# A change to a kernel

A Trainium2 kernel in raw Bass. Each change is traced through the code before it is run; then its result is given, and at the end why.

## The inputs

From the reference program:

~~~python
D_MODEL = 2048
BATCH = 1
SEQ = 256
DEPTH = 1
CHUNK = 64
EPS = 1e-6
A_HEADS = 8
A_DK = 128
A_DV = 128
A_CONV = 4
A_QK = A_HEADS * A_DK
A_V = A_HEADS * A_DV
B_HEADS = 4
B_DK = 128
B_DV = 256
B_GATE_RANK = 16
B_GATE_NORM = 16.0
B_QK = B_HEADS * B_DK
B_V = B_HEADS * B_DV
N_GROUPS = 4
EXP_PER_GROUP = 8
N_EXPERTS = N_GROUPS * EXP_PER_GROUP
TOPK_IN_GROUP = 2
D_FF_EXPERT = 512
ROW_BLOCK = 128
IN_SPLITS = (A_QK, A_QK, A_V, A_V, A_HEADS, A_HEADS,
             B_QK, B_QK, B_V, B_V, B_GATE_RANK, D_MODEL, D_MODEL)
IN_COLS = 2 * A_QK + 2 * A_V + 2 * A_HEADS + 2 * B_QK + 2 * B_V + B_GATE_RANK + 2 * D_MODEL
kernel_name = "hybrid_gdn_gla_hiermoe_block"
_drawn_inputs = setup_inputs
def setup_inputs(seed: int = 0) -> dict:
    key = jax.random.key(seed)
    ks = jax.random.split(key, 24)
    L, D = DEPTH, D_MODEL
    nrm = jax.random.normal
    dt = jnp.exp(jax.random.uniform(ks[4], (L, A_HEADS)) * (jnp.log(0.1) - jnp.log(0.001)) + jnp.log(0.001))
    return {
        "x": nrm(ks[0], (BATCH, SEQ, D), jnp.float32),
        "norm_mix": 1.0 + 0.01 * nrm(ks[1], (L, D)),
        "w_in": nrm(ks[2], (L, D, IN_COLS)) * D ** -0.5,
        "conv_a": nrm(ks[3], (L, A_CONV, 2 * A_QK + A_V)) * A_CONV ** -0.5,
        "a_log": jnp.log(jax.random.uniform(ks[5], (L, A_HEADS), minval=1.0, maxval=16.0)),
        "dt_bias": dt + jnp.log(-jnp.expm1(-dt)),
        "a_norm": 1.0 + 0.01 * nrm(ks[6], (L, A_DV)),
        "w_gk2": nrm(ks[7], (L, B_GATE_RANK, B_QK)) * B_GATE_RANK ** -0.5,
        "b_gk": 0.1 * nrm(ks[8], (L, B_QK)),
        "b_norm": 1.0 + 0.01 * nrm(ks[9], (L, B_DV)),
        "w_oa": nrm(ks[10], (L, A_V, D)) * A_V ** -0.5,
        "w_ob": nrm(ks[11], (L, B_V, D)) * B_V ** -0.5,
        "w_out": nrm(ks[12], (L, D, D)) * D ** -0.5,
        "norm_ffn": 1.0 + 0.01 * nrm(ks[13], (L, D)),
        "w_rg": nrm(ks[14], (L, D, N_GROUPS)) * D ** -0.5,
        "b_rg": 0.01 * nrm(ks[15], (L, N_GROUPS)),
        "w_re": nrm(ks[16], (L, D, N_GROUPS, EXP_PER_GROUP)) * D ** -0.5,
        "b_re": 0.01 * nrm(ks[17], (L, N_GROUPS, EXP_PER_GROUP)),
        "w1": nrm(ks[18], (L, N_EXPERTS, D, D_FF_EXPERT)) * D ** -0.5,
        "w3": nrm(ks[19], (L, N_EXPERTS, D, D_FF_EXPERT)) * D ** -0.5,
        "w2": nrm(ks[20], (L, N_EXPERTS, D_FF_EXPERT, D)) * D_FF_EXPERT ** -0.5,
        "norm_final": 1.0 + 0.01 * nrm(ks[21], (D,)),
    }
def setup_inputs(seed=0):
    import zlib
    import numpy as np
    out = dict(_drawn_inputs(seed))
    spreads = {}
    factors = {'norm_mix': 3.005,
     'a_norm': 8.0,
     'b_norm': 4.419,
     'norm_ffn': 3.853,
     'b_rg': 64.0,
     'b_re': 39.336,
     'norm_final': 30.522}
    for name, (base, spread) in spreads.items():
        noise = np.random.default_rng([zlib.crc32(name.encode()), seed]).standard_normal(out[name].shape)
        drawn = base * np.exp(spread * noise) if base else spread * noise
        out[name] = __import__('jax').numpy.asarray(drawn.astype(out[name].dtype))
    for name, factor in factors.items():
        out[name] = (out[name] * factor).astype(out[name].dtype)
    return out
~~~

## The kernel

This version passes the check below. Parts that the changes do not touch are left out, as marked.

~~~python
from contextlib import ExitStack
import concourse.bass as bass
from concourse import mybir
F32 = mybir.dt.float32
F32R = mybir.dt.float32r
I32 = mybir.dt.int32
ALU = mybir.AluOpType
ACT = mybir.ActivationFunctionType
AX = mybir.AxisListType
P = 128
D = 2048
SEQ = 256
NM = SEQ // P
KT = D // P
CB = 512
NC = D // CB
HT = KT // 2
SLOT = HT * CB
CT = 4
CHUNK = CT * CB
HALF = D // 2
BCH = KT // CT
EPS = 1e-6
A_HEADS, A_D, TAPS = 8, 128, 4
B_HEADS, B_DK, B_DV, RANK = 4, 128, 256, 16
GATE_NORM = 16.0
GH = 4
NG = A_HEADS // GH
GU = GH * NM
QSCALE = float(A_D) ** -0.5
AQ = A_HEADS * A_D
BQK, BV = B_HEADS * B_DK, B_HEADS * B_DV
C_AQ, C_AK, C_AV, C_AZ = 0, AQ, 2 * AQ, 3 * AQ
C_BETA = 4 * AQ
C_BQ = C_BETA + 2 * A_HEADS
C_BK = C_BQ + BQK
C_BV = C_BK + BQK
C_BG = C_BV + BV
C_LR = C_BG + BV
C_MA = C_LR + RANK
C_MB = C_MA + D
NSM = 2 * A_HEADS + RANK
LEVELS = [1 << i for i in range(7)]
GROUPS, EPG = 4, 8
NE = GROUPS * EPG
FF = 512
FT = FF // P
CAP = 64
PAIRS = NE // 2
NEG = -3.0e38
SMALL = 16 * 12
PRE = 2
BLOCKS = ([("gla", i, C_BQ + CB * i) for i in (2, 3, 0, 1, 4, 5)]
          + [("gdn0", i, c) for i, c in enumerate((C_AQ, C_AK, C_AV, C_AZ))]
          + [("gdn1", i, c + CB) for i, c in enumerate((C_AQ, C_AK, C_AV))]
          + [("gateB", i, C_MB + CB * i) for i in range(PRE)]
          + [("gdn1", 3, C_AZ + CB)]
          + [("gateA", i, C_MA + CB * i) for i in range(NC)])
def by_channel(b):
    which, i, _ = BLOCKS[b]
    return (which == "gla" and i < 2) or (which in ("gdn0", "gdn1") and i < 3)
def evicted(b):
    same = sum(by_channel(c) == by_channel(b) for c in range(b + 1))
    return ("zT" if by_channel(b) else "z"), same
Z_BLOCKS = sum(not by_channel(b) for b in range(len(BLOCKS)))
RING_A = 4
NSPLIT = 3
RAW_M = 3
RING_M = 8
MS = 2 * CT * CB
PER_PAIR = 12
UNROLL = 2
EARLY_SLOTS = 5
GLA_STEPS = (["rbc", "small", "cw", "smallT", "blrT", "gc", "gkT", "lv_eye"]
             + [f"lv{b}" for b in LEVELS] + ["kd", "bS", "bo0", "bo1", "obT0", "obT1"])
GDN_STEPS = (["gcb", "ssq", "ktok", "vtok", "khT", "A", "PT", "Y1"]
             + [f"{w}{b}" for b in LEVELS[1:] for w in ("Tt", "Y", "dU") if b > 2 or w != "Tt"]
             + ["u0", "wT", "S", "v1", "oi", "o", "oaT"])
STEPS = GLA_STEPS + [f"{s}.{g}" for g in range(NG) for s in GDN_STEPS]
FIRST_BLOCKS = 2
SPAN_BLOCKS = [7, 4 + PRE, 1 + NC]
SPANS = [
    {"small": 1, "smallT": 0, "cw": 1, "blrT": 2, "gc": 1, "gkT": 6, "lv_eye": 2, "lv1": 2, "lv2": 1,
     "lv4": 2, "lv8": 1, "lv16": 2, "lv32": 1, "lv64": 2, "kd": 1, "bo1": 3},
] + [
    {f"{k}.0": v for k, v in
     {"gcb": 9, "ssq": 2, "vtok": 1, "khT": 1, "PT": 1, "dU2": 1, "dU4": 1, "dU8": 1, "dU16": 1, "dU32": 1,
      "dU64": 1, "Y1": 1, "o": 3}.items()},
    {f"{k}.1": v for k, v in
     {"gcb": 8, "ssq": 1, "vtok": 1, "khT": 1, "PT": 0, "dU2": 1, "dU4": 1, "dU8": 1, "dU16": 1, "dU32": 1,
      "dU64": 1, "Y1": 1, "o": 2}.items()},
]
def fillers():
    out = {s: [] for s in STEPS}
    q = FIRST_BLOCKS * BCH
    for span, blocks in zip(SPANS, SPAN_BLOCKS):
        assert sum(span.values()) == blocks * BCH, span
        for s in STEPS:
            n = span.get(s, 0)
            out[s] = out[s] + list(range(q, q + n))
            q += n
    assert q == len(BLOCKS) * BCH
    return out
FILL = fillers()
def build(nc, x, norm_mix, w_in, conv_a, a_log, dt_bias, a_norm, w_gk2, b_gk, b_norm, w_oa, w_ob, w_out,
          norm_ffn, w_rg, b_rg, w_re, b_re, w1, w3, w2, norm_final, y):
    x_v = x[0].rearrange("(m p) d -> p m d", p=P)
    y_v = y[0].rearrange("(m p) d -> p m d", p=P)
    win_v = w_in[0].rearrange("(p k) n -> p k n", k=KT)
    wout_v = w_out[0].rearrange("(k p) n -> p k n", p=P)
    woa_v = w_oa[0].rearrange("(k p) n -> p k n", p=P)
    wob_v = w_ob[0].rearrange("(k p) n -> p k n", p=P)
    w1_v = w1[0].rearrange("e (p k) f -> e p (k f)", k=KT)
    w3_v = w3[0].rearrange("e (p k) f -> e p (k f)", k=KT)
    w2_v = w2[0].rearrange("e (p t) n -> e p (t n)", t=FT)
    w2_h = w2[0].rearrange("e (p t) n -> e p t n", t=FT)
    with ExitStack() as ctx:
        semaphores = {}
        def sem(name):
            if name not in semaphores:
                semaphores[name] = ctx.enter_context(nc.semaphore(name))
            return semaphores[name]
        FREE = 53200
        ARENA = nc.sbuf_base + (-nc.sbuf_base) % 32
        arena = ctx.enter_context(nc.sbuf_tensor("arena", [P, FREE], F32))
        rounds_i = ctx.enter_context(nc.sbuf_tensor("rounds_i", [P, 2], I32))
        def cut(at, size):
            return arena[:, at:at + size], at + size
        def split_tensor(name, at, size):
            t = nc.alloc_sbuf_tensor_at(name, [P, size], F32R, offset=ARENA + 4 * at)
            return t[:, :]
        H0 = 0
        hTh = split_tensor("hT_hi", H0, KT * SEQ).rearrange("p (k t) -> p k t", k=KT)
        H1 = H0 + KT * SEQ
        hTl = split_tensor("hT_lo", H1, KT * SEQ).rearrange("p (k t) -> p k t", k=KT)
        OAB = H1 + KT * SEQ
        oaT_f, at = cut(OAB, A_HEADS * SEQ)
        obT_f, at = cut(at, A_HEADS * SEQ)
        oaT = oaT_f.rearrange("p (k t) -> p k t", k=A_HEADS)
        obT = obT_f.rearrange("p (k t) -> p k t", k=A_HEADS)
        RM = at
        MIX = 6 * NM * CB + 12840 + 4 * NM * CB
        RA = RM + MIX
        ringA, at = cut(RA, RING_A * CHUNK)
        ringA = ringA.rearrange("p (s n) -> p s n", s=RING_A)
        w_hi, w_lo = [], []
        SPLIT0 = RA + RAW_M * CHUNK
        for i in range(RING_A):
            w_lo.append(split_tensor(f"w_lo{i}", RA + i * CHUNK, CHUNK))
        for i in range(NSPLIT):
            w_hi.append(split_tensor(f"w_hi{i}", at, CHUNK))
# ... lines 152 to 158 stand in the diff
        ident, at = cut(at, P)
        upT, at = cut(at, P)
        ones, at = cut(at, P)
        iota, at = cut(at, CAP)
        identc, at = cut(at, P // 2)
        MASKS = at
        mask = {}
        for b in LEVELS:
            mask[b], at = cut(at, P)
        wsm, at = cut(at, KT * (GROUPS + NE))
        cw, at = cut(at, 3 * A_HEADS * TAPS)
        zs, at = cut(at, NM * NSM)
        nmix, at = cut(at, KT)
        nffn, at = cut(at, KT)
        anorm, at = cut(at, 1)
        bnorm, at = cut(at, 2)
        bgk, at = cut(at, B_HEADS)
        alog, at = cut(at, A_HEADS)
        dtb, at = cut(at, A_HEADS)
        half16 = NM * A_HEADS
        beta, at = cut(at, half16)
        gdec, at = cut(at, half16)
        xa, at = cut(at, half16)
        na, at = cut(at, half16)
        gcol, at = cut(at, half16)
        gdif, at = cut(at, half16)
        eg, at = cut(at, half16)
        ekd, at = cut(at, half16)
        bhalf, at = cut(at, half16)
        beg, at = cut(at, half16)
        ss1, at = cut(at, NM)
        rstd, at = cut(at, NM)
        rstdh, at = cut(at, NM)
        ssqk, at = cut(at, 16)
        rqk, at = cut(at, 16)
        rms, at = cut(at, 16)
        rmf, at = cut(at, 16)
        pw, at = cut(at, 16)
        ss2, at = cut(at, NM)
        rstd2, at = cut(at, NM)
        nfft, at = cut(at, KT)
        ssp, at = cut(at, NM * NC)
        bias, at = cut(at, GROUPS + NE)
        rbc, at = cut(at, SEQ)
        rbcq, at = cut(at, SEQ)
        rdiag, at = cut(at, NM * P)
        brg, bre = bias[:, 0:GROUPS], bias[:, GROUPS:GROUPS + NE]
        assert at <= FREE, at
        zs3 = zs.rearrange("p (m c) -> p m c", m=NM)
        def mh(t):
            return t.rearrange("p (m h) -> p m h", m=NM)
        at = RM
        Z1_AT = at
        Z1, at = cut(at, 6 * NM * CB)
        TEMPS = at
        LAST = RM + MIX - 4 * NM * CB
        Z0, _ = cut(LAST, 4 * NM * CB)
        xs0 = Z0.rearrange("p (m d) -> p m d", m=NM)
        gateA = xs0
        names = {}
        def temps(base, sizes):
            at = base
            for n, s in sizes:
                names[n], at = cut(at, s)
# ... lines 223 to 231 left out
        convw = arena[0:TAPS, TEMPS:TEMPS + 3 * AQ]
# ... lines 233 to 242 left out
        at = RM + EARLY_SLOTS * MS
# ... lines 244 to 247 left out
        sqs, at = cut(at, CB)
        assert at <= RA, (at, RA)
        h2, _ = cut(H1, NM * D)
        h2 = h2.rearrange("p (m k c) -> p m k c", m=NM, k=KT)
        at = SPLIT0
        xeT, at = cut(at, KT * P)
        xeT = xeT.rearrange("p (k s) -> p k s", k=KT)
# ... lines 255 to 259 left out
        aT, at = cut(at, FT * P)
        hid, at = cut(at, FF)
# ... lines 262 to 265 left out
        sel, at = cut(at, NM * P)
        pos, at = cut(at, NM * NE)
        Wt, at = cut(at, NM * NE)
        Mt, at = cut(at, NM * NE)
        assert at <= consts, (at, consts)
        selg, at = cut(RM + (EARLY_SLOTS + 2) * MS, NM * P)
        assert at <= SPLIT0, (at, SPLIT0)
        nfin, junk = ringM[0][:, 0:D], ringM[1]
        xn = ringM[2][:, 0:NM * HALF].rearrange("p (m n) -> p m n", m=NM)
        at = MASKS
# ... lines 276 to 285 left out
        small_w = [split_tensor(f"small_{n}", TEMPS + 9216 + KT * NSM * i, KT * NSM) for i, n in enumerate(("hi", "lo"))]
        o_hi = [split_tensor(f"o{b}_hi", TEMPS + 4096 * i, 2048) for i, b in enumerate("ab")]
        o_lo = [split_tensor(f"o{b}_lo", TEMPS + 4096 * i + 2048, 2048) for i, b in enumerate("ab")]
        MRG = TEMPS + 8192
        tb = arena[:, MRG:MRG + NM * CB].rearrange("p (m n) -> p m n", m=NM)
        tyb = arena[:, MRG + 1024:MRG + 2048].rearrange("p (m n) -> p m n", m=NM)
# ... lines 292 to 296 left out
        def drained(step):
            base, _, g = step.partition(".")
# ... lines 299 to 314 left out
        def wait(eng, what):
            eng.wait_ge(sem(what[0]), what[1])
# ... lines 317 to 329 left out
        block = ctx.enter_context(nc.Block())
        CH_MIX = BCH * len(BLOCKS)
        MERGE, at_chunk = [], CH_MIX
        for c in list(range(PRE, NC)) + list(range(PRE)):
            a_at = at_chunk + (BCH if c >= PRE else 0)
            b_at = a_at + A_HEADS // CT
            at_chunk = b_at + A_HEADS // CT
            MERGE.append((c, a_at, b_at, at_chunk))
        CH_MERGE = at_chunk
        CHUNKS = CH_MERGE + BCH * NC
        def chunks_before(i):
            return FIRST_BLOCKS * BCH + sum(len(FILL[s]) for s in STEPS[:i])
        class Splitter:
            def __init__(self, split, evacuate, lag=0):
                self.x, self.blocks, self.split, self.evacuate, self.lag = 0, 0, split, evacuate, lag
            def follow(self, end):
                while self.x < end:
                    if self.x + NSPLIT < CHUNKS:
                        self.split(self.x + NSPLIT)
                    self.x += 1
                    self.evacuate_to(self.x - self.lag)
            def evacuate_to(self, end):
                while self.blocks < min(end, CH_MIX) // BCH:
                    self.evacuate(self.blocks)
                    self.blocks += 1
            def before(self, step, most=CHUNKS):
                i = STEPS.index(step)
                end, last = chunks_before(i), chunks_before(i - 1) if i else 0
                self.seen = end
                self.follow(min(end - min(1, end - last), self.x + most))
                if most == CHUNKS:
                    self.evacuate_to(end)
            def rest(self):
                self.follow(self.seen)
        @block.sync
        def _(sp):
            sp.dma_start(xs0[:, 0, :], x_v[:, 0, :]).then_inc(sem("x_in0"), 16)
            sp.dma_start(nmix, norm_mix[0].rearrange("(p k) -> p k", k=KT)).then_inc(sem("nmix_in"), 16)
            sp.dma_start(xs0[:, 1, :], x_v[:, 1, :]).then_inc(sem("x_in1"), 16)
            def load(x, src):
                if x >= RING_A:
                    sp.wait_ge(sem("chunk"), x - RING_A + 1)
                sp.dma_start(ringA[:, x % RING_A, :].rearrange("p (k n) -> p k n", k=CT), src)\
                    .then_inc(sem(f"raw{x % RING_A}"), 16)
            _, _, c = BLOCKS[0]
            for h, name in enumerate(("part_in", "raw0")):
                sp.dma_start(ringA[:, 0, h * 2 * CB:(h + 1) * 2 * CB].rearrange("p (k n) -> p k n", k=2),
                             win_v[:, 2 * h:2 * h + 2, c:c + CB]).then_inc(sem(name), 16)
            x = 1
            for b, (_, _, c) in enumerate(BLOCKS):
                for h in range(1 if b == 0 else 0, BCH):
                    load(x, win_v[:, h * CT:(h + 1) * CT, c:c + CB])
                    x += 1
            for c, *_ in MERGE:
                if c >= PRE:
                    for h in range(BCH):
                        load(x, win_v[:, h * CT:(h + 1) * CT, C_MB + c * CB:C_MB + (c + 1) * CB])
                        x += 1
                for v in (woa_v, wob_v):
                    for h in range(A_HEADS // CT):
                        load(x, v[:, h * CT:(h + 1) * CT, c * CB:(c + 1) * CB])
                        x += 1
            for c in range(NC):
                if c == 1:
# ... lines 394 to 426 stand in the diff
            end = more_rounds * (PAIRS // UNROLL) + (PAIRS // UNROLL - 1)
            with sp.Fori(1, end) as i:
                with sp.Fori(i & (PAIRS // UNROLL - 1), (i & (PAIRS // UNROLL - 1)) + 1) as p:
                    for u in range(UNROLL):
                        load_pair(p * UNROLL + u, i * UNROLL, u, 0, PER_PAIR)
            load_pair(PAIRS - 2, more_rounds * PAIRS + (PAIRS - 2), 0, 0, PER_PAIR)
            load_pair(PAIRS - 1, more_rounds * PAIRS + (PAIRS - 2), 1, 0, RING_M - 2)
            def last_slot(j, piece):
                slot = (PER_PAIR + j) % RING_M
                if piece == 0:
                    sp.wait_ge(sem("slotM_free"),
                               more_rounds * (PAIRS * PER_PAIR) + ((PAIRS - 1) * PER_PAIR + j + 1))
                return ringM[slot], f"slotM{slot // 2}"
            for piece in range(2):
                for e in range(2):
                    slot, name = last_slot(RING_M - 2 + e, piece)
                    sp.dma_start(slot[:, piece * D:(piece + 1) * D],
                                 w3_v[2 * (PAIRS - 1) + e, :, (2 + piece) * D:(3 + piece) * D])\
                        .then_inc(sem("part_in" if piece else name), 16)
            for half in range(2):
                for piece, (t0, t1) in enumerate(((0, 2), (2, 4)) if half == 0 else ((0, 2), (2, 3), (3, 4))):
                    for e in range(2):
                        slot, name = last_slot(RING_M + 2 * half + e, piece)
                        sp.dma_start(slot[:, t0 * HALF:t1 * HALF].rearrange("p (t n) -> p t n", t=t1 - t0),
                                     w2_h[2 * (PAIRS - 1) + e, :, t0:t1, half * HALF:(half + 1) * HALF])\
                            .then_inc(sem(f"w2_tail{half + piece - 1}" if piece else name), 16)
            sp.wait_ge(sem("slotM_free"), more_rounds * (PAIRS * PER_PAIR) + (PAIRS * PER_PAIR + RING_M - 4))
            sp.dma_start(nfin, norm_final.partition_broadcast(P)).then_inc(sem("nfin_in"), 16)
            for m in range(NM):
                for h, name in enumerate(("y_lo", "y_hi")):
                    wait(sp, (name, m + 1))
                    sp.dma_start(y_v[:, m, h * HALF:(h + 1) * HALF], x1[:, m, h * HALF:(h + 1) * HALF])\
                        .then_inc(sem("y_out"), 16)
            sp.wait_ge(sem("y_out"), 32 * NM)
        @block.gpsimd
        def _(pool):
            links = [0]
            def link(ins):
                links[0] += 1
                ins.then_inc(sem("pool_link"), 1)
                pool.wait_ge(sem("pool_link"), links[0])
            nc.gpsimd.memset(ident, 0.0)
            nc.gpsimd.memset(ones, 1.0)
            nc.gpsimd.memset(pw, -0.5)
            link(nc.gpsimd.memset(upT, 1.0))
            nc.gpsimd.affine_select(out=ident, in_=ident, compare_op=ALU.not_equal, fill=1.0, base=0,
                                    pattern=[[-1, P]], channel_multiplier=1).then_inc(sem("ident"), 1)
            link(nc.gpsimd.affine_select(out=upT, in_=upT, compare_op=ALU.is_ge, fill=0.0, base=0,
                                         pattern=[[1, P]], channel_multiplier=-1))
            def masks(upper):
                for b in LEVELS:
                    i = nc.gpsimd.memset(mask[b], 1.0)
                link(i)
                for part in range(2):
                    for b in LEVELS:
                        mb = P // (2 * b)
                        if upper:
                            base, st = ((-1000, [[-2 * b, mb], [1000, 2], [0, b]]) if part == 0
                                        else (b - 1, [[2 * b, mb], [0, 2], [0, b]]))
                        else:
                            base, st = ((-b, [[-2 * b, mb], [-1000, 2], [0, b]]) if part == 0
                                        else (2 * b - 1, [[2 * b, mb], [0, 2], [0, b]]))
                        v = mask[b].rearrange("p (m s r) -> p m s r", s=2, r=b)
# ... lines 490 to 502 left out
            w3d = wsm[:, 0:KT * NSM].rearrange("p (k c) -> p k c", k=KT)
# ... lines 504 to 512 left out
            small(nffn, norm_ffn[0].rearrange("(p k) -> p k", k=KT), "small_in")
# ... lines 514 to 516 left out
            link(nc.gpsimd.tensor_scalar(ss1, ss1, 1.0 / D, EPS, ALU.mult, ALU.add))
# ... lines 518 to 531 left out
            for g in range(NG):
# ... lines 533 to 556 left out
                for i, b in list(enumerate(LEVELS))[1:-1]:
# ... lines 558 to 572 left out
            wr = wsm.rearrange("p (k c) -> p k c", k=KT)
            small(wr[:, :, 0:GROUPS], w_rg[0].rearrange("(k p) g -> p k g", k=KT), "wr_in")
            small(wr[:, :, GROUPS:GROUPS + NE], w_re[0].rearrange("(k p) g e -> p k (g e)", k=KT), "wr_in")
            small(nfft, norm_ffn[0].rearrange("(k p) -> p k", k=KT), "wr_in")
            pool.wait_ge(sem("wr_in"), 48)
            nc.gpsimd.tensor_tensor(wr, wr, nfft.unsqueeze(2).to_broadcast([P, KT, GROUPS + NE]), ALU.mult)\
                .then_inc(sem("wr"), 1)
            wait(pool, ("ss2", 1))
            link(nc.gpsimd.tensor_scalar(ss2, ss2, 1.0 / D, EPS, ALU.mult, ALU.add))
# ... lines 582 to 623 left out
        def _(act):
            def high(x):
                act.wait_ge(sem(f"raw{x % RING_A}"), 16 * (x // RING_A + 1))
                if x >= NSPLIT:
                    act.wait_ge(sem("chunk"), x - NSPLIT + 1)
                nc.scalar.activation(w_hi[x % NSPLIT], ringA[:, x % RING_A, :], ACT.Copy).then_inc(sem("w_hi"), 1)
            def evac(b):
                if by_channel(b):
                    return
                which, i, _ = BLOCKS[b]
                act.wait_ge(sem("chunk"), BCH * (b + 1))
# ... lines 635 to 658 left out
            act.wait_ge(sem("nmix_in"), 16)
            high_tokens(0)
            act.wait_ge(sem("part_in"), 16)
# ... lines 662 to 672 left out
            for m in range(NM):
                nc.scalar.activation(Z1[:, m * D:(m + 1) * D], xs0[:, m, :], ACT.Square,
# ... lines 675 to 678 left out
            nc.scalar.activation(small_w[0], wsm[:, 0:KT * NSM], ACT.Copy).then_inc(sem("small_split"), 1)
# ... lines 680 to 709 left out
            for i, b in enumerate(LEVELS):
# ... lines 711 to 735 left out
            for g in range(NG):
# ... lines 737 to 766 left out
                for i, b in enumerate(LEVELS[1:]):
# ... lines 768 to 794 left out
            for i, o in enumerate((oaT_f, obT_f)):
                nc.scalar.activation(o_hi[i], o, ACT.Copy).then_inc(sem("o_hi"), 1)
            def high_columns(j):
                c = MERGE[j][0]
# ... lines 799 to 801 left out
            for j, (c, a_at, b_at, end) in enumerate(MERGE):
                if c >= PRE:
                    sp_.follow(a_at)
                    act.wait_ge(sem("chunk"), a_at)
# ... lines 806 to 815 left out
            for c in range(NC):
                sp_.follow(min(CH_MERGE + BCH * (c + 1) + 1, CHUNKS))
# ... lines 818 to 834 left out
            def h2_piece(b):
                for m in range(NM):
                    nc.scalar.activation(h2[:, m, 4 * b:4 * b + 4, :],
                                         x1[:, m, :].rearrange("p (c k) -> p k c", k=KT)[:, 4 * b:4 * b + 4, :],
# ... lines 839 to 854 left out
            def gate_and_transpose(n):
                act.wait_ge(sem("slotM_free"), n * PER_PAIR + RING_M + 4)
# ... lines 857 to 859 left out
            def expert_pair(n, u):
                gate_and_transpose(n)
                weights_out(n + 1, 1 - u)
                for k in range(NC):
                    if k < NC - 1:
                        act.wait_ge(sem("down"), n * (NC - 1) + k + 1)
                    else:
                        act.wait_ge(sem("slotM_free"), n * PER_PAIR + (RING_M + PER_PAIR))
# ... lines 868 to 876 left out
            def squares(k, m):
                act.wait_ge(sem("xadd"), last * 8 + (8 + 2 * k + m + 1))
                nc.scalar.activation(junk[:, (2 * k + m) * CB:(2 * k + m + 1) * CB], x1[:, m, k * CB:(k + 1) * CB],
                                     ACT.Square, scale=float(D) ** -0.5,
                                     accum_out=ssq4[:, m, k:k + 1]).then_inc(sem("ss3"), 1)
            def evict(k):
                if k % 2 == 0:
                    act.wait_ge(sem("down"), last * (NC - 1) + k // 2 + 1)
                else:
                    act.wait_ge(sem("slotM_free"), last * PER_PAIR + (RING_M + 8 + 2 * (k // 2 + 1)))
# ... lines 887 to 904 left out
        def _(dve):
# ... lines 906 to 926 left out
            dve.wait_ge(sem("nmix_in"), 16)
# ... lines 928 to 935 left out
            def evac(b):
                if not by_channel(b):
                    return
                which, i, _ = BLOCKS[b]
                dve.wait_ge(sem("chunk"), BCH * (b + 1))
# ... lines 941 to 959 left out
            tt(small_w[1], wsm[:, 0:KT * NSM], small_w[0].bitcast(F32), ALU.subtract).then_inc(sem("small_split"), 1)
# ... lines 961 to 1025 left out
            for i, b in enumerate(LEVELS):
# ... lines 1027 to 1086 left out
            for g in range(NG):
# ... lines 1088 to 1146 left out
                for i, b in enumerate(LEVELS[1:]):
# ... lines 1148 to 1190 left out
            for i, o in enumerate((oaT_f, obT_f)):
                dve.wait_ge(sem("o_hi"), i + 1)
                tt(o_lo[i], o, o_hi[i].bitcast(F32), ALU.subtract).then_inc(sem("o_lo"), 1)
            def low_columns(j):
                c = MERGE[j][0]
                dve.wait_ge(sem("mTh"), j + 1)
                stt(hTl[:, CT * c:CT * (c + 1), :].rearrange("p k t -> p (k t)"), psum[:, 6 * CB:8 * CB], 0.5,
                    hTh[:, CT * c:CT * (c + 1), :].rearrange("p k t -> p (k t)").bitcast(F32), ALU.mult,
                    ALU.subtract).then_inc(sem("mT"), 1)
            for j, (c, a_at, b_at, end) in enumerate(MERGE):
# ... lines 1201 to 1204 left out
                dve.wait_ge(sem("chunk"), b_at)
# ... lines 1206 to 1209 left out
                dve.wait_ge(sem("chunk"), end)
# ... lines 1211 to 1226 left out
            for c in range(NC):
                cs = slice(c * CB, (c + 1) * CB)
                sp_.follow(CH_MERGE + BCH * (c + 1))
                for m in range(NM):
                    if c == NC - 1 and m == 0:
                        wait(dve, ("first_part", 1))
                    else:
                        dve.wait_ge(sem("chunk"), CH_MERGE + BCH * (c + 1))
# ... lines 1235 to 1332 left out
            def expert_pair(n, u, more):
# ... lines 1334 to 1336 left out
                dve.wait_ge(sem("slotM_free"), n * PER_PAIR + 2 * RING_M)
# ... lines 1338 to 1376 left out
            for m in range(NM):
                wait(dve, ("pool_end", 2 * NM + m + 1))
                stt(x1[:, m, HALF:D], x1[:, m, HALF:D], rstd2[:, m:m + 1], nfin[:, HALF:D], ALU.mult, ALU.mult)\
                    .then_inc(sem("y_hi"), 1)
        @block.tensor
        def _(pe):
# ... lines 1383 to 1389 left out
            def chunk(x, m_banks, lhs, k0, start, stop, rows0=False):
# ... lines 1391 to 1401 left out
                i.then_inc(sem("chunk"), 1)
            def chunk_by_channel(x, b, h):
# ... lines 1404 to 1406 left out
                for k in range(CT):
                    for head in range(GH):
                        o = banks[:, head * SEQ:(head + 1) * SEQ]
                        cs = slice(k * CB + head * P, k * CB + (head + 1) * P)
                        first = h == 0 and k == 0 and head % 2 == 0
                        last = h == BCH - 1 and k == CT - 1 and head % 2 == 1
                        mm(o, wh[:, cs], hTh[:, h * CT + k, :], start=first, stop=False)
                        mm(o, wh[:, cs], hTl[:, h * CT + k, :], start=False, stop=False)
                        i = mm(o, wl[:, cs], hTh[:, h * CT + k, :], start=False, stop=last)
                i.then_inc(sem("chunk"), 1)
            def project(x):
# ... lines 1418 to 1422 left out
                chunk(x, (bank(2 * (b % 2)), bank(2 * (b % 2) + 1)), (hTh, hTl), h * CT, h == 0, h == BCH - 1)
# ... lines 1424 to 1426 left out
            def keep_running(times):
                for _ in range(times):
# ... lines 1429 to 1431 left out
            for m in range(NM):
                pe.wait_ge(sem(f"x_in{m}"), 16)
                for i in range(8):
                    for k in range(2):
                        j = tr(bank(i)[:, (k * NM + m) * P:(k * NM + m + 1) * P], xs0[:, m, 2 * i + k::KT], ident)
# ... lines 1437 to 1449 left out
            i.then_inc(sem("chunk"), 1)
# ... lines 1451 to 1458 left out
            sh, sl_ = [t.rearrange("p (k c) -> p k c", k=KT) for t in small_w]
            for k in range(KT):
# ... lines 1461 to 1463 left out
                i = mm(o, sh[:, k, :], hTl[:, k, :], start=False, stop=(k == KT - 1))
# ... lines 1465 to 1508 left out
            for j, b in enumerate(LEVELS):
# ... lines 1510 to 1565 left out
            for g in range(NG):
# ... lines 1567 to 1605 left out
                for j, b in enumerate(LEVELS[1:]):
# ... lines 1607 to 1679 left out
            def transpose_merged(j):
                c = MERGE[j][0]
                pe.wait_ge(sem("merged"), j + 1)
                if j:
                    pe.wait_ge(sem("mT"), j)
# ... lines 1685 to 1689 left out
            for j, (c, *_) in enumerate(MERGE):
                if c >= PRE:
                    if j:
                        pe.wait_ge(sem("tb"), j)
                    for h in range(BCH):
                        chunk(x, (bank(0), bank(1)), (hTh, hTl), h * CT, h == 0, h == BCH - 1)
                        x += 1
                for w, got in enumerate(("gya", "gyb")):
# ... lines 1698 to 1701 left out
                    for h in range(A_HEADS // CT):
                        chunk(x, (bank(2 + 2 * w), bank(3 + 2 * w)), (oh[w], ol[w]), h * CT, h == 0,
# ... lines 1704 to 1708 left out
            wr = wsm.rearrange("p (k c) -> p k c", k=KT)
            def transpose_x1(c):
                if c:
                    wait(pe, ("x1T", c))
                else:
                    wait(pe, ("gyb", NC))
                if c == NC - 1:
                    for m in range(NM):
                        pe.wait_ge(sem("x1"), 2 * c + m + 1)
                        for k in range(CT):
                            i = tr(bank(4 + m)[:, k * P:(k + 1) * P],
                                   x1[:, m, (CT * c + k) * P:(CT * c + k + 1) * P], ident)
                        i.then_inc(sem("x1Tp"), 1)
                    return
                pe.wait_ge(sem("x1"), 2 * (c + 1))
                for k in range(CT):
                    for m in range(NM):
                        i = tr(bank(4 + k // 2)[:, ((k % 2) * NM + m) * P:((k % 2) * NM + m + 1) * P],
                               x1[:, m, (CT * c + k) * P:(CT * c + k + 1) * P], ident)
                i.then_inc(sem("x1Tp"), 1)
            def route(c):
                wait(pe, ("wr", 1))
                wait(pe, ("x1T", c + 1))
                for m in range(NM):
                    if c == NC - 1:
                        wait(pe, ("x1T", c + m + 1))
                    for k in range(CT):
                        i = mm(bank(6 + m, R), x1c[c % 2][:, k, m * P:(m + 1) * P],
                               wr[:, CT * c + k, :], start=(c == 0 and k == 0), stop=(c == NC - 1 and k == CT - 1))
                i.then_inc(sem("logits"), 1)
            for c in range(NC):
                if c >= 2:
                    pe.wait_ge(sem("x1"), 2 * (c - 1))
                elif c == 1:
                    pe.wait_ge(sem("gya"), NC)
                else:
                    pe.wait_ge(sem("tb"), NC - PRE)
                for h, (k_block, *_) in enumerate(MERGE):
                    if c == 0:
                        if h == 2:
                            transpose_merged(NC - 1)
                        pe.wait_ge(sem("mT"), h + 1)
                    chunk(x, (bank(2 * (c % 2)), bank(2 * (c % 2) + 1)), (hTh, hTl), k_block * CT, h == 0,
                          h == BCH - 1, rows0=(x == CHUNKS - 1))
                    x += 1
                    if c and h == 1:
                        transpose_x1(c - 1)
                    if c and h == 2:
                        route(c - 1)
            assert x == CHUNKS
            transpose_x1(NC - 1)
            route(NC - 1)
            keep_running(14)
            wait(pe, ("M0", 1))
            mm(bank(5)[:, 0:2], upT, rt["M0"][:, 0:2], start=True, stop=True)
            mm(bank(5)[:, 2:4], upT, rt["M0"][:, 2:4], start=True, stop=False)
            mm(bank(5)[:, 2:4], ones, rt["M0"][:, 0:2], start=False, stop=True).then_inc(sem("ranks0"), 1)
            keep_running(6)
            def ranks():
                wait(pe, ("Mt", 1))
                mm(bank(1)[:, 0:NE], upT, Mt[:, 0:NE], start=True, stop=True)
                mm(bank(1)[:, NE:2 * NE], upT, Mt[:, NE:2 * NE], start=True, stop=False)
                mm(bank(1)[:, NE:2 * NE], ones, Mt[:, 0:NE], start=False, stop=True).then_inc(sem("ranks"), 1)
                mm(bank(4, NE), ones, Mt[:, 0:NE], start=True, stop=False)
                mm(bank(4, NE), ones, Mt[:, NE:2 * NE], start=False, stop=True).then_inc(sem("ranks"), 1)
            pe.sem_inc(sem("slotM_free"), RING_M)
            pe.sem_inc(sem("gath"), 4)
            pe.sem_inc(sem("combT"), 1)
            pe.sem_inc(sem("xadd"), 8)
            def gather(n, b, first=False):
                if first:
                    pe.wait_ge(sem("h2"), 2 * (b + 1))
                if not first or b >= 2:
                    pe.wait_ge(sem("xe"), n * 4 + (b - 1))
                for k in range(4):
                    for m in range(NM):
                        i = mm(bank(2 + b % 2)[:, k * P:(k + 1) * P], h2[:, m, 4 * b + k, :],
                               sel[:, m * P:(m + 1) * P], start=(m == 0), stop=(m == NM - 1))
                i.then_inc(sem("gath"), 1)
            def weights_in(n):
                if isinstance(n, int) and n == 0:
                    wait(pe, ("first_sel", 2))
                else:
                    pe.wait_ge(sem("selg"), n)
                for m in range(NM):
                    tr(bank(1)[:, m * P:(m + 1) * P], sel[:, m * P:(m + 1) * P], ident)
                for m in range(NM):
                    i = mm(bank(1)[:, SEQ:SEQ + 1], selg[:, m * P:(m + 1) * P], ones[:, 0:1], start=(m == 0),
                           stop=(m == NM - 1))
                i.then_inc(sem("combT"), 1)
            def last_down(n, u, arrived):
                def combine(k):
                    pe.wait_ge(sem("ylo"), n * NC + (k + 1))
                    for m in range(NM):
                        j = 2 * k + m
                        if j >= 4:
                            pe.wait_ge(sem("xadd"), n * 8 + (j + 5))
                        ms = slice(m * P, (m + 1) * P)
                        mm(bank(j % 4), comb[u][:, ms], y_hi[k], start=True, stop=False)
                        mm(bank(j % 4), comb[u][:, ms], y_lo[k], start=False, stop=True).then_inc(sem("cmb"), 1)
                for piece in range(4):
                    half, tp = divmod(piece, 2)
                    if tp:
                        wait(pe, (f"w2_tail{half}", 32))
                    else:
                        src = arrived(8 + 2 * half)
                    for t in range(2):
                        if piece == 3 and t:
                            wait(pe, ("w2_tail2", 32))
                        for k in range(2):
                            for e in range(2):
                                i = mm(bank(4 + 2 * half + k)[e * CAP:(e + 1) * CAP, :],
                                       aT[:, (2 * tp + t) * P + e * CAP:(2 * tp + t) * P + (e + 1) * CAP],
                                       src[e][:, tp * D + t * HALF + k * CB:tp * D + t * HALF + (k + 1) * CB],
                                       start=(tp == 0 and t == 0), stop=(tp == 1 and t == 1))
                            if tp == 1 and t == 1 and k == 0:
                                i.then_inc(sem("down"), 1)
                    if tp:
                        i.then_inc(sem("slotM_free"), 2)
                    if piece:
                        combine(piece - 1)
                combine(NC - 1)
            def expert_pair(n, it, u, more, first=False):
# ... lines 1832 to 1838 stand in the diff
                    if w:
                        if first:
                            weights_in(n)
                        pe.wait_ge(sem("comb"), n + 1)
                    for q in range(4):
                        if first and w == 0:
                            pe.wait_ge(sem("xe"), q + 1)
                            if q == 1:
# ... lines 1847 to 1852 stand in the diff
                            wait(pe, ("part_in", 48))
                        for k in range(CT * q, CT * q + CT):
                            for e in range(2):
                                if first:
                                    rows = src[q % 2][:, (e * CT + k % CT) * CB:(e * CT + k % CT + 1) * CB]
                                else:
                                    rows = src[e][:, (k % 8) * CB:(k % 8 + 1) * CB]
                                i = mm(bank(w)[e * CAP:(e + 1) * CAP, :], xeT[:, k, e * CAP:(e + 1) * CAP], rows,
                                       start=(k == 0), stop=(k == KT - 1))
                        if first:
                            i.then_inc(sem("slotM_free"), 1)
                        elif q % 2:
                            i.then_inc(sem("slotM_free"), 2)
                if more:
                    pe.wait_ge(sem("sel"), n + 1)
                    gather(n + 1, 0)
                pe.wait_ge(sem("hid"), n + 1)
                for t in range(FT):
                    i = tr(bank(0)[:, t * P:(t + 1) * P], hid[:, t::FT], ident)
                i.then_inc(sem("actT"), 1)
                if more:
                    weights_in(n + 1)
                    gather(n + 1, 1)
                pe.wait_ge(sem("aT"), n + 1)
                pe.wait_ge(sem("xadd"), n * 8 + 8)
                if not more:
                    return last_down(n, u, arrived)
                for t in range(FT):
                    if t % 2 == 0:
                        src = arrived(8 + t)
                    for k in range(NC):
                        for e in range(2):
                            i = mm(bank(4 + k)[e * CAP:(e + 1) * CAP, :],
                                   aT[:, t * P + e * CAP:t * P + (e + 1) * CAP],
                                   src[e][:, (t % 2) * D + k * CB:(t % 2) * D + (k + 1) * CB],
                                   start=(t == 0), stop=(t == FT - 1))
                        if t == FT - 1 and k < NC - 1:
                            i.then_inc(sem("down"), 1)
                    if t % 2:
                        i.then_inc(sem("slotM_free"), 2)
                for k in range(NC):
                    if k % 2 == 0:
                        gather(n + 1, 2 + k // 2)
                    if k < 2:
                        pe.wait_ge(sem("ylo"), n * NC + 2 * (k + 1))
                    for m in range(NM):
                        if k >= 2:
                            pe.wait_ge(sem("xadd"), n * 8 + (8 + 2 * (k - 2) + m + 1))
                        ms = slice(m * P, (m + 1) * P)
                        mm(bank(4 + 2 * (k % 2) + m), comb[u][:, ms], y_hi[k], start=True, stop=False)
                        mm(bank(4 + 2 * (k % 2) + m), comb[u][:, ms], y_lo[k], start=False, stop=True)\
                            .then_inc(sem("cmb"), 1)
            wait(pe, ("first_sel", 1))
            for b in range(2):
                gather(0, b, first=True)
            expert_pair(0, 0, 0, True, first=True)
            wait(pe, ("rounds_ready", 1))
            more_rounds = pe.value_load(rounds_i[0:1, 1:2], min_val=0, max_val=SEQ // CAP - 1)
            expert_pair(1, 0, 1, True)
            end = more_rounds * (PAIRS // UNROLL) + (PAIRS // UNROLL - 1)
            with pe.Fori(1, end) as i:
                for u in range(UNROLL):
                    expert_pair(i * UNROLL + u, i, u, True)
            expert_pair(more_rounds * PAIRS + (PAIRS - 2), end, 0, True)
            expert_pair(more_rounds * PAIRS + (PAIRS - 1), end, 1, False)
_INS = ["x", "norm_mix", "w_in", "conv_a", "a_log", "dt_bias", "a_norm", "w_gk2", "b_gk", "b_norm", "w_oa", "w_ob",
        "w_out", "norm_ffn", "w_rg", "b_rg", "w_re", "b_re", "w1", "w3", "w2", "norm_final"]
def kernel(**inputs):
# ... lines 1921 to 1930 left out
    args.append(nc.dram_tensor("out_y", (1, SEQ, D), _mybir.dt.float32, kind="ExternalOutput").ap())
# ... lines 1932 to 1934 left out
~~~

## The check

Each version is built for the chip and then run in the instruction-level simulator with its race detector on. The run must end, and the outputs must be finite and agree with the reference within bounds. A version can fail by a data race, a semaphore race, a deadlock, NaN or inf, wrong values, a read of memory that it has not written, or a refusal by the build. The simulator fills memory that was never written with NaN and refuses most reads of bytes that still belong to an earlier tile. The race detector takes semaphore waits and drains, with what follows from them, as order. Queue order serves between TensorE's matmuls and transposes, except in the row-tile case below; on another engine it does not order a compute instruction's write after an earlier compute instruction's read, whatever the distance. It also counts as data races, when nothing orders them, two engines on one PSUM bank and 32-partition quadrant, reads included; two matmuls from different row tiles of one tiling mode into one bank and quadrant; and two Pool instructions in which different Q7 cores both read or both write the same 16 partitions, the cores being counted from each operand's start partition. A wait on an engine's compute instruction covers its earlier compute instructions. Most reads of SBUF or PSUM bytes last written under another tensor's name are refused, padding included.

## Change 1, to the kernel above

~~~diff
--- before.py
+++ after.py
@@ -152,7 +152,8 @@
             at += CHUNK
         slot_at = [RM + MS * i for i in range(EARLY_SLOTS)] + [RM + MS * (EARLY_SLOTS + 1), H0, RM + MS * EARLY_SLOTS]
         assert RA <= RM + MS * (EARLY_SLOTS + 1)
-        ringM = [arena[:, a:a + MS] for a in slot_at]
+        ringM = [arena[:, a:a + MS] for a in slot_at[-1:] + slot_at[:-1]]
+        first_in = [arena[:, a:a + MS] for a in slot_at[:-1] + [SPLIT0 + KT * P]]
         consts = at
         x1 = arena[:, OAB:OAB + NM * D].rearrange("p (m d) -> p m d", m=NM)
         at = consts
@@ -394,33 +395,42 @@
                     wait(sp, ("o_lo", 2))
                     for m in range(NM):
                         sp.dma_start(x1[:, m, :], x_v[:, m, :]).then_inc(sem("x_back"), 16)
-                for h, *_ in MERGE:
+                for at, (h, *_) in enumerate(MERGE):
                     load(x, wout_v[:, h * CT:(h + 1) * CT, c * CB:(c + 1) * CB])
                     x += 1
+                    if c == 2 and at % 2:
+                        e = at // 2
+                        wait(sp, ("mT", NC))
+                        sp.dma_start(first_in[0][:, e * D:(e + 1) * D], w1_v[e, :, 0:D])\
+                            .then_inc(sem("slotM0" if e else "x_in1"), 16)
             assert x == CHUNKS
-            def load_pair(pair, n, u, lo, hi):
+            def load_pair(pair, n, u, lo, hi, shifted=False):
                 for j in range(lo, hi):
                     part, e = divmod(j, 2)
                     v, q = ((w1_v, w3_v, w2_v)[part // 2], part % 2)
                     slot = (PER_PAIR * u + j) % RING_M
-                    sp.wait_ge(sem("slotM_free"), n * PER_PAIR + (PER_PAIR * u + j + 1))
+                    if not shifted:
+                        sp.wait_ge(sem("slotM_free"), n * PER_PAIR + (PER_PAIR * u + j + 1))
+                    elif PER_PAIR * u + j > RING_M:
+                        sp.wait_ge(sem("slotM_free"), PER_PAIR * u + j)
                     sp.dma_start(ringM[slot], v[bass.ds(pair * 2 + e, 1), :, q * MS:(q + 1) * MS]
                                  .rearrange("a p n -> (a p) n")).then_inc(sem(f"slotM{slot // 2}"), 16)
             def load_quarters(lo, hi):
                 for j in range(lo, hi):
                     v, q = (w1_v, w3_v)[j // 4], j % 4
-                    sp.dma_start(ringM[j].rearrange("p (e n) -> p e n", e=2),
+                    sp.dma_start(first_in[j].rearrange("p (e n) -> p e n", e=2),
                                  v[0:2, :, q * D:(q + 1) * D].rearrange("e p n -> p e n"))\
                         .then_inc(sem(f"slotM{j // 2}"), 16)
-            wait(sp, ("mT", NC))
-            load_quarters(0, EARLY_SLOTS)
+            load_quarters(1, EARLY_SLOTS)
+            wait(sp, ("chunk", CHUNKS - 1))
+            load_quarters(EARLY_SLOTS, EARLY_SLOTS + 1)
             wait(sp, ("chunk", CHUNKS))
-            load_quarters(EARLY_SLOTS, RING_M - 1)
+            load_quarters(EARLY_SLOTS + 1, RING_M)
             wait(sp, ("ss2", 1))
             wait(sp, ("logits", NC))
-            load_quarters(RING_M - 1, RING_M)
-            load_pair(0, 0, 0, RING_M, PER_PAIR)
-            load_pair(1, 0, 1, 0, PER_PAIR)
+            load_pair(0, 0, 0, RING_M, PER_PAIR, shifted=True)
+            load_pair(1, 0, 1, 0, 2 * RING_M - PER_PAIR, shifted=True)
+            load_pair(1, 0, 1, 2 * RING_M - PER_PAIR, PER_PAIR)
             wait(sp, ("rounds_ready", 1))
             rounds = sp.value_load(rounds_i[0:1, 0:1], min_val=1, max_val=SEQ // CAP)
             more_rounds = sp.value_load(rounds_i[0:1, 1:2], min_val=0, max_val=SEQ // CAP - 1)
@@ -1832,7 +1842,7 @@
                 def arrived(j):
                     at = PER_PAIR * u + j
                     pe.wait_ge(sem(f"slotM{at % RING_M // 2}"), it * 96 + 32 * (at // RING_M + 1))
-                    return [ringM[at % RING_M + e] for e in range(2)]
+                    return [(first_in if first and j < RING_M else ringM)[at % RING_M + e] for e in range(2)]
                 if not first:
                     pe.wait_ge(sem("xe"), n * 4 + 4)
                 for w in range(2):
@@ -1847,6 +1857,8 @@
                                 ranks()
                             if q in (1, 2):
                                 gather(n, q + 1, first=True)
+                        if first and w == 0 and q == 0:
+                            wait(pe, ("x_in1", 32))
                         if q % 2 == 0:
                             src = arrived(4 * w + q)
                         elif w and q == 3 and not more:
~~~

### Trace

1. The hunks, in order.
 - `ringM` is rotated by one, and a new list `first_in` is made from `slot_at[:-1]` plus `SPLIT0 + KT * P`.
 - In sync, the output-weight loop gains `at`. At c == 2 with `at` odd, it waits on `mT` and loads `first_in[0]` in two halves, on `x_in1` (e=0) and `slotM0` (e=1).
 - `load_pair` gains `shifted`, which alters the `slotM_free` waits. `load_quarters` writes `first_in`.
 - The order and waits of the quarter loads change. Slot 5 now follows chunk CHUNKS-1, and slots 6 and 7 follow CHUNKS.
 - In tensor, `arrived` picks `first_in` for j < 8 of the first pair, and a wait on `x_in1` at 32 is added at w=0, q=0.

2. Addresses in words. RM = 8192 + 4096 = 12288, MIX = 23080, RA = 35368, SPLIT0 = 35368 + 6144 = 41512, and MS = 4096.
 - `slot_at` = 12288, 16384, 20480, 24576, 28672, 36864, 0, 32768.
 - New `ringM` = 32768, 12288, 16384, 20480, 24576, 28672, 36864, 0.
 - New `first_in` = 12288, 16384, 20480, 24576, 28672, 36864, 0, 43560.
 - So `ringM[j+1]` is `first_in[j]` for j = 0..6. `ringM[0]` is separate, and `first_in[7]` covers 43560 to 47656.

3. Is the region free when `first_in[0]` is loaded? The wait is `("mT", NC)`, as before for 12288. The load is now issued after fewer chunk loads. `mT` reaches 4 only after all four merges have been transposed and split, so the merge inputs in Z1 have been consumed by then. The remaining output projection writes x1 at 8192..12288, and `sqs` lies between 32768 and RA. No printed reader of 12288..16384 remains.

4. Can that `mT` wait stall the ring? Tensor runs `transpose_merged(NC - 1)` at c=0, h=2, which needs only two output chunks. Sync has by then issued the loads through c=2, at=1. The fourth `mT` does not depend on later loads, so there is no cycle. The name `at` is local to the sync function, and no printed line there needs the outer one.

5. Is slot 5 (36864..40960) free after `chunk` reaches CHUNKS-1? There are 20 blocks, so CH_MIX = 80, CH_MERGE = 80 + 24 = 104 and CHUNKS = 120. The last chunk, 119, uses ring slot 119 % 4 = 3, at 41512..43560, which is disjoint. Slots 0 to 2 were last used by chunks 116 to 118, which that wait covers.

6. Is 43560..47656 free for `first_in[7]`? It is `w_hi[0]` and `w_hi[1]`, and the load follows `chunk` CHUNKS, so the matmuls are finished. The names after `xeT` are in lines 255 to 259, left out. The sizes from `aT` on, with 4096 words for `y_hi` and `y_lo`, fit before `consts` at 49704, but the exact placement cannot be confirmed. The load writes as `arena` and the matmul reads as `arena`, so the name agrees.

7. Do the shifted waits protect the bytes? `slotM_free` starts at 8, and each first-pair quarter adds 1.
 - j=8 goes to `ringM[0]` at 32768, with `8 > RING_M` false, so no free wait. It follows `ss2` and `logits`, the waits that formerly guarded that address.
 - j=9 writes `ringM[1]` = `first_in[0]` and waits for 9, which means quarter 0 is finished.
 - j=10 and j=11 wait for 10 and 11 and write `first_in[1]` and `first_in[2]`.
 - Pair 1, j=0..3 wait for 12..15 and write `first_in[3..6]`.
 - Pair 1, j=4 waits for 17 and rewrites `ringM[0]` after its w2 use.
 The byte reuse is guarded.

8. Do the counting semaphores keep the same guard? `arrived(0)` waits `slotM0` at 32. The intended contributors are the e=1 half of slot 0 (16) and quarter 1 (16); the e=0 half is on `x_in1`, raised from 16 to 32. Total 32, as needed. `x_in1` is sound: its second increment is issued only after `mT` NC, far behind the printed wait at 16.

9. Which other increments can reach `slotM0` before tensor passes the wait at q=0? j=8 has slot 0, so `then_inc(sem(f"slotM{slot // 2}"), 16)` raises `slotM0`. Its issue follows `logits` only. Tensor, after `route(NC - 1)`, still has `keep_running`, the ranks matmuls, the selection wait, two gathers and `xe` before the `slotM0` wait. Nothing on sync between quarter 1 and j=8 waits for quarter 1 to land. Thus 32 can be made with either quarter 1 or j=8. The Trainium skill's DMA page says completion is not FIFO per issuing engine, and that two in-flight DMAs sharing a semaphore can satisfy a wait before the earlier has landed. Before the change, j=8 waited for `slotM_free` 9, i.e. after quarter 0 and so after this wait.

10. Is this the only site? Tensor waits once per two quarters.
 - `slotM1` at 32 is awaited at w=0, q=2, after quarter 1 raised `slotM_free` to 10. j=10 (slot 2, `slotM1`) is issued at 10, so its increment can precede that wait.
 - `slotM2` at 32 is awaited at w=1, q=0. Pair 1's j=0 (slot 4, `slotM2`) is issued at 12, reached by w=0, q=3.
 - `slotM3` at 32 is awaited at w=1, q=2. Pair 1's j=2 (slot 6, `slotM3`) is issued at 14, reached at w=1, q=1.
 The data moved up by one slot, but the semaphore index `slot // 2` did not, so each even slot's refill increments a semaphore whose first wait is still ahead.

11. Could another wait close this? At q=0 the added `x_in1` wait covers only the e=0 half. The `slotM_free` waits prove earlier quarters were read, not that the later slot of the next pair landed. Quarters 2 and 3 are not awaited by anything tensor does before its `slotM1` wait. The `chunk`, `ss2` and `logits` waits concern compute. The question stays open at four places.

12. Weighing. Space, slot reuse and the early load hold on the printed lines. The increment of j=8 is unordered with the `slotM0` wait at 32 on every schedule; it is met first, and three like cases follow. If the premature pass happened, a weight read would also race its DMA, but the ambiguous wait is the root. The forecast is a semaphore race.

Verdict before the run: it fails with a semaphore race (chance of passing: 9 in 100).

### Result

The version failed with a semaphore race.

~~~text
SemaphoreRace: PE (I-8320) waits for semaphore $112 slotM0 >= 32, which can be met by SP (I-324) (incremented it to 32) and also by SP (I-335) (incremented it to 48): on hardware the wait may pass after either.
~~~

## Trying a fix

Steps 9 and 10 found this fault: I-324 and I-335 are alternative DMA increments for the PE wait on slotM0 at 32. The first eight quarters need semaphores that no refill touches, with slotM counts lowered by 32. The w2_tail names and part_in stay idle until the last pair and serve all four sites.

~~~diff
--- before.py
+++ after.py
@@ -403,5 +403,5 @@
                         wait(sp, ("mT", NC))
                         sp.dma_start(first_in[0][:, e * D:(e + 1) * D], w1_v[e, :, 0:D])\
-                            .then_inc(sem("slotM0" if e else "x_in1"), 16)
+                            .then_inc(sem("w2_tail0" if e else "x_in1"), 16)
             assert x == CHUNKS
             def load_pair(pair, n, u, lo, hi, shifted=False):
@@ -421,5 +421,5 @@
                     sp.dma_start(first_in[j].rearrange("p (e n) -> p e n", e=2),
                                  v[0:2, :, q * D:(q + 1) * D].rearrange("e p n -> p e n"))\
-                        .then_inc(sem(f"slotM{j // 2}"), 16)
+                        .then_inc(sem(f"w2_tail{j // 2}" if j < 6 else "part_in"), 16)
             load_quarters(1, EARLY_SLOTS)
             wait(sp, ("chunk", CHUNKS - 1))
@@ -1820,10 +1820,10 @@
                     half, tp = divmod(piece, 2)
                     if tp:
-                        wait(pe, (f"w2_tail{half}", 32))
+                        wait(pe, (f"w2_tail{half}", 64))
                     else:
                         src = arrived(8 + 2 * half)
                     for t in range(2):
                         if piece == 3 and t:
-                            wait(pe, ("w2_tail2", 32))
+                            wait(pe, ("w2_tail2", 64))
                         for k in range(2):
                             for e in range(2):
@@ -1842,6 +1842,9 @@
                 def arrived(j):
                     at = PER_PAIR * u + j
-                    pe.wait_ge(sem(f"slotM{at % RING_M // 2}"), it * 96 + 32 * (at // RING_M + 1))
-                    return [(first_in if first and j < RING_M else ringM)[at % RING_M + e] for e in range(2)]
+                    if first and j < RING_M:
+                        wait(pe, (f"w2_tail{j // 2}", 32) if j < 6 else ("part_in", 48))
+                        return first_in[j:j + 2]
+                    pe.wait_ge(sem(f"slotM{at % RING_M // 2}"), it * 96 + 32 * (at // RING_M))
+                    return [ringM[at % RING_M + e] for e in range(2)]
                 if not first:
                     pe.wait_ge(sem("xe"), n * 4 + 4)
@@ -1863,5 +1866,5 @@
                             src = arrived(4 * w + q)
                         elif w and q == 3 and not more:
-                            wait(pe, ("part_in", 48))
+                            wait(pe, ("part_in", 80))
                         for k in range(CT * q, CT * q + CT):
                             for e in range(2):
~~~

Each early wait now counts exactly its own DMAs: 32 on each w2_tail name, and 16 + 32 on part_in. The tail loads come after those waits through slotM_free, so 64 and 80 are exact too. Each slotM count loses one round of 32; j=8 and j=9 give slotM0 its first 32. No name is added. The risks are a left-out wait on part_in or a slotM name, the reuse of x_in1, and the left-out tiles near 43560. A pass is likely. Chance of passing: 83 in 100.

The patched version passed the check.

The pass confirms that separate names for the first eight quarters, with the `slotM` counts lowered by 32, remove the race; the patched version was not run on a chip. It cures the fault and gives up no part of the change: the shifted loads and their waits stay. The text before the patch says that the names "stay idle until the last pair", but `part_in` already gets 16 from the first half of chunk 0, as the 16 + 32 after the patch counts.

## Why change 1 failed

The rule is that a wait that counts DMA increments still in flight is sound only if every increment it does not count is ordered after the wait, or after the increments it does count. The Trainium skill's DMA page gives the reason: DMAs in flight on one semaphore can fill a count before the earlier data has landed. A chip could therefore multiply stale weights. In the passing kernel j=8 waited for `slotM_free` at 9, which first-pair quarter 0 supplies only after tensor's wait.

The trace in hindsight. The forecast was right, by the right cause, and step 9 decided it. One false phrase there is "Its issue follows `logits` only": the printed queue also has the waits for `chunk` at CHUNKS and `ss2` ahead of it. None orders it after the `slotM0` wait. Step 4's "by then" is also wrong if it means tensor's c=0, h=2: the load at c=2, at=1 is chunk 113 and waits for `chunk` at 110, so sync issues it only after tensor has passed that point; the absence of a cycle stands. Step 10's three further sites follow from the code, but the message does not report them; the patched version removes them too. Step 6 admits that the placement after `xeT` rests on left-out lines, and step 3's place for `sqs` does as well. The patched version keeps those addresses and passed, which settles both for the simulator.

To carry over. When a change shifts which buffer a DMA refills but keeps the semaphore index, check for each counted wait whether a load that it does not count can increment that semaphore while ordered neither after the wait nor after the increments that the wait counts.
